# A change to a kernel

A Trainium2 kernel in raw Bass. Each change is traced through the code before it is run; then its result is given, and at the end why.

## The inputs

From the reference program:

~~~python
D_MODEL = 1024
BATCH = 1
SEQ = 256
DEPTH = 2
N_MEM = 256
A_HEADS = 4
A_QK_DIM = 64
A_V_DIM = 2 * A_QK_DIM
A_QK_COLS = A_HEADS * 2 * A_QK_DIM
A_WIDTH = A_HEADS * A_V_DIM
POOL_WINDOWS = (2, 4, 8, 16)
POOL_GROUPS = len(POOL_WINDOWS)
POOL_GROUP_DIM = (D_MODEL // 2) // POOL_GROUPS
POOL_WIDTH = POOL_GROUPS * POOL_GROUP_DIM
EVEN_IN = 2 * A_QK_COLS + A_WIDTH + POOL_WIDTH
EVEN_MIX = A_WIDTH + POOL_WIDTH
CONV_WIDTH = 3
CONV_DIM = D_MODEL
X_HEADS = 4
X_HEAD_DIM = D_MODEL // X_HEADS
D_FF = 4 * D_MODEL
REL_BUCKETS = 32
REL_MAX_EXACT = REL_BUCKETS // 2
REL_MAX_DIST = 128
Q_BLOCK = 128
N_EVEN = (DEPTH + 1) // 2
N_ODD = DEPTH // 2
EPS = 1e-6
DEPTH_2 = 1
FOX_HEADS = 8
FOX_HEAD_DIM = 64
FOX_WIDTH = FOX_HEADS * FOX_HEAD_DIM
RET_HEADS = 4
RET_HEAD_DIM = 128
RET_WIDTH = RET_HEADS * RET_HEAD_DIM
MIX_WIDTH = FOX_WIDTH + RET_WIDTH
D_FF_2 = 4 * D_MODEL
RET_CHUNK = 128
ROPE_BASE = 10000.0
N_MOD = 6
IN_COLS = 4 * FOX_WIDTH + FOX_HEADS + 4 * RET_WIDTH
def setup_inputs(seed=0):
    out = dict(first_inputs(seed))
    for name, value in second_inputs(seed + 1).items():
        if name != "x":
            out[name + "_2"] = value
    return out
def setup_inputs(seed=0):
    import zlib
    import numpy as np
    out = dict(_drawn_inputs(seed))
    spreads = {}
    factors = {'mem_norm_g': 8.0,
     'norm_xattn_g': 8.0,
     'final_norm_g': 2.728,
     'lambda_q1': 8.0,
     'subln_g': 4.621,
     'q_norm_gain_2': 8.0,
     'k_norm_gain_2': 8.0,
     'fox_out_gain_2': 30.102,
     'ret_out_gain_2': 27.244}
    for name, (base, spread) in spreads.items():
        noise = np.random.default_rng([zlib.crc32(name.encode()), seed]).standard_normal(out[name].shape)
        drawn = base * np.exp(spread * noise) if base else spread * noise
        out[name] = __import__('jax').numpy.asarray(drawn.astype(out[name].dtype))
    for name, factor in factors.items():
        out[name] = (out[name] * factor).astype(out[name].dtype)
    return out
~~~

## The kernel

This version passes the check below. Parts that the changes do not touch are left out, as marked.

~~~python
from contextlib import ExitStack
import math
import numpy as np
import concourse.bass as bass
from concourse import mybir
F32 = mybir.dt.float32
F32R = mybir.dt.float32r
BF16 = mybir.dt.bfloat16
ALU = mybir.AluOpType
ACT = mybir.ActivationFunctionType
AX_X = mybir.AxisListType.X
P = 128
D = 1024
S = 256
T = S // P
KC = D // P
NB = 512
HC = KC // 2
HALF = HC * NB
RING = 4
# ... lines 21 to 64 left out
UNIT = {}
# ... lines 66 to 68 left out
    UNIT[_name] = len(UNITS)
# ... lines 70 to 75 left out
ORDER = []
# ... lines 77 to 84 left out
POS = {half: p for p, half in enumerate(ORDER)}
# ... lines 86 to 90 left out
class Signal:
    def __init__(self, sem, labels):
        self.sem = sem
# ... lines 94 to 96 left out
    def at(self, label):
        return self.sem, self.value[label]
    def up(self, label):
        assert self.order[self.raised] == label, (self.order[self.raised], label)
        self.raised += 1
        return self.sem, 1
def constants():
# ... lines 104 to 126 left out
    decay = np.where(diff[:, None, :] >= 0,
# ... lines 128 to 141 left out
def program(nc, ctx, d, out):
    def sb(name, shape, dt=F32):
        return ctx.enter_context(nc.sbuf_tensor(name, shape, dt))
    def sem(name):
        return ctx.enter_context(nc.semaphore(name))
    def signal(name, labels):
        return Signal(sem(name), labels)
    raw = sb("raw", [P, RING, HC, NB])
    hi = sb("hi", [P, RING, HC, NB], F32R)
    lo = sb("lo", [P, RING, HC, NB], F32R)
    xt = sb("xt", [P, KC, 2, S], F32R)
    xt_hi, xt_lo = xt[:, :, 0, :], xt[:, :, 1, :]
    yt_hi = sb("yt_hi", [P, KC, S], F32R)
    yt_lo = sb("yt_lo", [P, KC, S], F32R)
    with nc.sbuf_tensor("mt", [P, KC, 2, S], F32R) as mt:
# ... lines 157 to 162 left out
    ident = sb("ident", [P, P])
# ... lines 164 to 175 left out
    lam = sb("lam", [P, 8])
# ... lines 177 to 181 left out
    gain_col, q_scale = sb("gain_col", [P, KC]), sb("q_scale", [P, T])
    ps = ctx.enter_context(nc.psum_tensor("ps", [P, 8, NB], F32))
# ... lines 184 to 191 left out
    def cut(ap, a):
        return ap.rearrange("p (a b) -> p a b", a=a)
# ... lines 194 to 199 left out
    kv_k, kv_v = w(5120, KC, S), w(7168, T, D)
# ... lines 201 to 203 left out
    gain, gain_rows = w(9216, D), w(9216, P)[0:KC]
    pool_t, a_t = w(10240, 4, S), w(10240, 2, 4, P)
    bucket_m, rel, bias_row = w(10368, 384), w(10752, 4), w(10756, 384)
    diff_o, diff_sq = w(0, 4, S), w(1024, 4, S)
    cq_t, p_t = w(0, KC, S), w(2048, 2, 4, P)
# ... lines 209 to 233 left out
    rq_t, rk_t, rv_nat = w(5120, 4, S), w(6144, 4, S), w(7168, T, NB)
    ret_p, decay_m = w(2048, 4, S + P), w(1024, 4, S)
    gate_m_row, scale_f_row, shift_f_row, gate_f_row = w(0, D), w(10240, D), w(4096, D), w(7168, D)
    gated = w(5120, 2 * T, NB)
    mod_dram = nc.dram_tensor("mod_rows", (48, P), F32, kind="Internal").ap()
    def mod_row(n):
        return bass.AP(tensor=mod_dram.tensor, offset=n * D, ap=[[0, P], [1, D]])
# ... lines 241 to 253 stand in the diff
    bias_stored, out_stored = sem("bias_stored"), sem("out_stored")
    stat_tiles = [(n, t) for n in STATS for t in range(T)]
    norm_tiles = [(n, t) for n in NORMS for t in range(T)]
    EARLY = [("mix0", t) for t in range(T)] + [("mem", t) for t in range(T)]
    SQ_ORDER = []
    for _n in STATS:
        if _n not in ("final", "mix2"):
            SQ_ORDER += [(_n, t, b) for t in range(T) for b in range(2)]
    ROOT_ORDER = [(n, t) for n, t, b in SQ_ORDER if b == 1]
    squares = signal("squares_summed", SQ_ORDER)
    mean_done = signal("mean_done", [x for x in ROOT_ORDER if x[0] != "mlp2"])
# ... lines 265 to 271 stand in the diff
    set_up = sem("constants_set")
    bias_masked = signal("bias_masked", [0, 1])
    pool_y_ready = signal("pool_y_ready", [0, 1])
    YT = [("pool", 0), ("pool", 1), ("diff", 0), ("diff", 1), ("conv", 0), ("conv", 1)]
    yt_ready = signal("yt_ready", YT)
    yt_hi_ready = signal("yt_hi_ready", YT[0:4] + [("x0", hd) for hd in range(4)] + YT[4:6]
                         + [("x1", hd) for hd in range(4)]
# ... lines 279 to 281 left out
    GROUPS = [(name, g) for name in ("d", "x0", "x1") for g in range(4)]
# ... lines 283 to 305 left out
    mod_turned, mod_stored = signal("mod_turned", [0, 1]), sem("mod_stored")
# ... lines 307 to 334 left out
    fill_count = [0] * 8
    def fill(label):
        return fills[label][1]
    def read(label):
        n, _, k = fills[label]
        return freed[n], k
    def free(label):
# ... lines 342 to 349 stand in the diff
    for _u in range(NU):
        name = NAME[_u]
        if (name in ("q0", "q1")
                or (name == "conv" and (_u - UNIT["conv"]) % 3 == 0)
                or (name in ("mlp0", "mlp1", "mlp2") and (_u - UNIT[name]) % 4 < 2
                    and (int(name[3]), (_u - UNIT[name]) // 4, (_u - UNIT[name]) % 4) not in BY_TILE)):
            MERGED.append(_u)
# ... lines 357 to 361 left out
    def _(pe):
        XT, YT_, MT = (xt_hi, xt_lo, xt), (yt_hi, yt_lo), (mt_hi, mt_lo, mt)
        def claim(n, label):
            if claims[n]:
                pe.wait_ge(freed[n], claims[n])
            claims[n] += 1
            fills[label] = (n, None, claims[n])
            return ps[:, n, :]
        def filled_by(mm, label):
            n, _, k = fills[label]
            fill_count[n] += 1
            fills[label] = (n, (filled[n], fill_count[n]), k)
            mm.then_inc(filled[n], 1)
        def used(mm, u, b, label=None):
            p = POS[(u, b)]
            mm.then_inc(half_used, 1)
            if label is not None:
                n, _, k = fills[label]
                fills[label] = (n, (half_used, p + 1), k)
        def need(u, b):
            pe.wait_ge(lo_ready, split_count(POS[(u, b)]))
# ... lines 383 to 385 left out
        def unit_w(u, x, banks, waits=((), ()), hooks={}):
            for b in range(2):
                slot = POS[(u, b)] % RING
                for j in range(4):
# ... lines 390 to 394 left out
                    if b == 0 and j % 2 == 0:
                        claim(banks[j // 2], ("u", u, j // 2))
                    o = ps[:, banks[j // 2], (j % 2) * S:(j % 2 + 1) * S]
                    for k in range(HC):
                        c = b * HC + k
                        for n, (xs, ws) in enumerate(((x[0], hi), (x[0], lo), (x[1], hi))):
                            mm = pe.matmul(o, ws[:, slot, k, j * P:(j + 1) * P], xs[:, c, :],
                                           start=(c == 0 and n == 0 and j % 2 == 0),
                                           stop=(c == KC - 1 and n == 2), skip_group_check=True)
                    if b == 1 and j == 1:
                        filled_by(mm, ("u", u, 0))
                used(mm, u, b, ("u", u, 1) if b else None)
        def unit_m(u, x, banks, waits=((), ()), hooks={}):
            for b in range(2):
                slot = POS[(u, b)] % RING
                for j in range(4):
# ... lines 411 to 415 left out
                    if b == 0:
                        claim(banks[j], ("u", u, j))
# ... lines 418 to 428 left out
        def tile_half(u, b, x, t, n, first, last, hooks={}, key=None, lower=None):
            slot = POS[(u, b)] % RING
            for k in range(HC):
                if key + (k,) in hooks:
                    hooks[key + (k,)]()
                c = b * HC + k
                for i, (xs, ws) in enumerate(((x[0], hi), (x[0], lo), (x[1], hi))):
                    if lower is not None and k == 0 and i == 2:
                        pe.wait_ge(*lower)
                    mm = pe.matmul(ps[:, n, :], xs[:, c, t * P:(t + 1) * P], ws[:, slot, k, :],
                                   start=(first and k == 0 and i == 0), stop=(last and k == HC - 1 and i == 2),
                                   skip_group_check=True)
            return mm
# ... lines 442 to 458 left out
        def pair(u, waits=((), ()), hooks={}, first=True, last=True):
# ... lines 460 to 469 left out
            for t in range(T):
                for n in range(2):
# ... lines 472 to 476 left out
                    mm = tile_half(u + n, 1, YT_, t, 2 * t + n, False, last, hooks, (1, n, t))
                    if last:
                        fills["u", u + n, t] = (2 * t + n, None, claims[2 * t + n])
                    if t == 0 and last:
                        filled_by(mm, ("u", u + n, t))
                    if t == 1:
                        used(mm, u + n, 1, ("u", u + n, t) if last else None)
        def transposes(n, t):
            pe.wait_ge(*normed.at((n, t)))
            for j in range(2):
                o = claim(turn_bank(t, j), (n, t, j))
                for k in range(HC):
                    c = j * HC + k
                    mm = pe.transpose(o[:, k * P:(k + 1) * P], hn[:, t, c * P:(c + 1) * P], ident[:, :])
                filled_by(mm, (n, t, j))
        def transposes_by_half(n, t):
            for j in range(2):
                pe.wait_ge(*rows_ready.at((n, t, j)))
                o = claim(turn_bank(t, j), (n, t, j))
                for k in range(HC):
                    c = j * HC + k
                    mm = pe.transpose(o[:, k * P:(k + 1) * P], hn[:, t, c * P:(c + 1) * P], ident[:, :])
                filled_by(mm, (n, t, j))
# ... lines 500 to 507 left out
        def turn_probs(grp, e, heads, tiles, part=0, n=6):
            o = claim(n, ("t", grp, part))
            for i, (a, b) in enumerate([(a, b) for a in heads for b in tiles]):
                mm = pe.transpose(o[:, i * P:(i + 1) * P], e[:, a, b * P:(b + 1) * P], ident[:, :])
            filled_by(mm, ("t", grp, part))
        def head_sums(name, halves, sq):
            pe.wait_ge(set_up, 4)
            pe.wait_ge(*hsq.at(name))
            o = claim(4, ("h", name))
            n = halves.shape[1]
            for t in range(T):
                for c in range(4):
                    mm = pe.matmul(o[:, (4 * t + c) * n:(4 * t + c + 1) * n],
                                   sq[:, c, t * P:(t + 1) * P], halves, start=True, stop=True,
                                   skip_group_check=True)
            filled_by(mm, ("h", name))
        def head_back(name, wide=None):
            pe.wait_ge(*hinverse.at(name))
            for b in range(2):
                o = claim(4 + b, ("b", name, b))
                for c in (2 * b, 2 * b + 1):
                    for t in range(T):
# ... lines 530 to 532 left out
                        mm = pe.matmul(o[:, (c % 2) * S + t * P:(c % 2) * S + (t + 1) * P],
                                       r, ident[:, :], start=True, stop=True, skip_group_check=True)
                filled_by(mm, ("b", name, b))
        def mod_turn(n, b):
            def run():
                pe.wait_ge(*mod_ready.at(n))
                o = claim(b, ("mod", n))
                filled_by(pe.transpose(o[0:24, 0:P], mod[:, 24 * n:24 * n + 24], ident[:, :]), ("mod", n))
# ... lines 541 to 561 stand in the diff
                pe.wait_ge(*rstd_done.at(("mix0", t)))
                c = stat_tiles.index(("mix0", t))
                mm = pe.matmul(o[:, t * P:(t + 1) * P], rstd[:, c:c + 1].to_broadcast((P, P)), ident[:, :],
                               start=True, stop=True, skip_group_check=True)
            filled_by(mm, "key_scale")
        pe.wait_ge(loaded["ident"], 16)
        pe.wait_ge(loaded["gain_mix0"], 16)
# ... lines 569 to 592 stand in the diff
        evicted(UNIT["l0_u"])
        for g in range(4):
            n = g // 2
            if g % 2 == 0:
                claim(4 + n, ("pool_t", n))
            for t in range(T):
                mm = pe.matmul(ps[:, 4 + n, (g % 2) * S + t * P:(g % 2 + 1) * S], u_nat[:, t, g * P:(g + 1) * P],
                               pool_m[:, t, g, t * P:], start=(t == 0), stop=(t == T - 1), skip_group_check=True)
            if g % 2 == 1:
                filled_by(mm, ("pool_t", n))
        def pooled():
            for g in range(4):
                n = g // 2
                if g % 2 == 0:
                    pe.wait_ge(*read(("pool_t", n)))
                    claim(6 + n, ("pool_y", n))
                mm = pe.matmul(ps[:, 6 + n, (g % 2) * S:(g % 2 + 1) * S], pool_w[:, g, :], pool_t[:, g, :],
                               start=True, stop=True, skip_group_check=True)
                if g % 2 == 1:
                    filled_by(mm, ("pool_y", n))
        unit_x(UNIT["l0_v"], XT, (2, 3),
               hooks={(0, 1): turn("mem")[0], (1, 0): turn("mem")[1], (1, 1): pooled})
        evicted(UNIT["l0_q"])
        evicted(UNIT["l0_k"])
        def diff_scores(g):
            def run():
                hg, qt = g // 2, g % 2
                nk = P * (qt + 1)
                for s in range(2):
                    o = claim(4 + s, ("s", ("d", g), s))
                    r = slice(64 * s, 64 * s + 64)
                    for a in range(2):
                        mm = pe.matmul(o[:, a * S:a * S + nk], q_t[r, 2 * hg + a, qt * P:(qt + 1) * P],
                                       k_t[r, 2 * hg + a, 0:nk], start=True, stop=True, skip_group_check=True)
                    filled_by(mm, ("s", ("d", g), s))
# ... lines 628 to 633 left out
        def diff_values(g):
            def run():
# ... lines 636 to 639 left out
                if qt == 0:
                    claim(7, ("o", ("d", hg)))
                for a in range(2):
                    for kt in range(qt + 1):
                        mm = pe.matmul(ps[:, 7, a * S + qt * P:a * S + (qt + 1) * P],
                                       v_nat[:, kt, (2 * hg + a) * P:(2 * hg + a + 1) * P],
                                       a_t[:, g % 2, a * (qt + 1) + kt, :],
                                       start=(kt == 0), stop=(kt == qt), skip_group_check=True)
                if qt == 1:
                    filled_by(mm, ("o", ("d", hg)))
# ... lines 650 to 652 left out
        unit_w(kv0, MT, (0, 1), split("mem"), {(0, 2): diff_scores(1), (1, 1): diff_turn(0)})
# ... lines 654 to 772 left out
        def forget_sums():
            pe.wait_ge(loaded["const2"], 16)
# ... lines 775 to 822 left out
        def fox_turned(n, b):
            def run():
# ... lines 825 to 827 left out
                for k in range(4):
# ... lines 829 to 833 left out
                    mm = pe.transpose(o[:, k * P:(k + 1) * P], src, ident[:, :])
                filled_by(mm, ("et", n))
            return run
        def fox_values(qt, b):
            def run():
# ... lines 839 to 842 left out
                o = claim(b, ("no", "fo", qt))
                for hd in range(8):
                    for kt in range(qt + 1):
                        p = e_t0[:, hd, :] if qt == 0 else e_t1[:, 2 * hd + kt, :]
                        mm = pe.matmul(o[:, hd * 64:(hd + 1) * 64], p, fv_nat[:, kt, hd * 64:(hd + 1) * 64],
                                       start=(kt == 0), stop=(kt == qt), skip_group_check=True)
                filled_by(mm, ("no", "fo", qt))
            return run
        def nat_turned(label, ready, src, t, b):
            def run():
                pe.wait_ge(*ready)
                o = claim(b, label)
                for k in range(4):
                    mm = pe.transpose(o[:, k * P:(k + 1) * P], src[:, t, k * P:(k + 1) * P], ident[:, :])
                filled_by(mm, label)
            return run
        unit_x(UNIT["rk"], XT, (0, 1), hooks={(0, 0): together(fox_turned(0, 6), fox_turned(1, 7)),
# ... lines 860 to 863 left out
        unit_x(UNIT["rv"], XT, (2, 3), hooks={(0, 0): fox_turned(5, 6), (0, 1): fox_values(1, 7), (1, 0): mod_turn(1, 6),
                                              (1, 1): together(*rq_turned)})
        def ret_scores(a):
            def run():
# ... lines 868 to 870 left out
                o = claim(4 + a, ("rs", a))
                pe.matmul(o[:, 0:S], rk_t[:, a, 0:P], rq_t[:, a, :], start=True, stop=True, skip_group_check=True)
                filled_by(pe.matmul(o[:, S:S + P], rk_t[:, a, P:S], rq_t[:, a, P:S], start=True, stop=True,
                                    skip_group_check=True), ("rs", a))
            return run
        unit_x(UNIT["fog"], XT, (0, 1), hooks={(0, 1): together(*rk_turned), (1, 0): together(ret_scores(0), ret_scores(1)),
                                               (1, 1): together(ret_scores(2), ret_scores(3))})
        def ret_values(qt, b):
            def run():
                for t in range(qt + 1):
                    pe.wait_ge(*read(("u", UNIT["rv"], t)))
                o = claim(b, ("no", "ro", qt))
                for a in range(4):
                    pe.wait_ge(*decayed.at((a, 1)))
                    for kt in range(qt + 1):
                        p = ret_p[:, a, qt * P:(qt + 1) * P] if kt == 0 else ret_p[:, a, S:S + P]
                        mm = pe.matmul(o[:, a * P:(a + 1) * P], p, rv_nat[:, kt, a * P:(a + 1) * P],
                                       start=(kt == 0), stop=(kt == qt), skip_group_check=True)
                filled_by(mm, ("no", "ro", qt))
# ... lines 890 to 892 left out
        unit_x(UNIT["rg"], XT, (2, 3), hooks={(0, 1): together(ret_values(0, 4), ret_values(1, 5)),
                                              (1, 0): mixed_turned["fo", 0], (1, 1): mixed_turned["fo", 1]})
        def late_heads(t):
            return lambda: pe.wait_ge(*read(("mixed", "ro", t)))
        pair(UNIT["out2"], ((read(("mixed", "fo", 0)), read(("mixed", "fo", 1))), ()),
             {(0, 0, 1): mixed_turned["ro", 0], (0, 1, 0): mixed_turned["ro", 1],
              (1, 0, 0): late_heads(0), (1, 0, 1): late_heads(1),
              (1, 1, 1, 3): lambda: transposes_by_half("mlp2", 0)})
# ... lines 901 to 914 stand in the diff
            if p == 6:
                sp.dma_start(flat(pool_w), d["pool_w"]).then_inc(loaded["pool"], 16)
                sp.dma_start(work[:, 5120:7168], d["pool"]).then_inc(loaded["pool"], 16)
            if p >= RING:
                sp.wait_ge(lo_ready, split_count(p - RING))
            sp.dma_start(raw[:, p % RING], d["weights"][2 * u + b]).then_inc(landed[p % RING], 16)
        last = UNIT["mlp2"] + 14
        for t in range(T):
            for n in range(2):
                sp.wait_ge(*read(("u", last + n, t)))
                blk = slice(n * NB, (n + 1) * NB)
                sp.dma_start(out[t * P:(t + 1) * P, blk], h[:, t, blk]).then_inc(out_stored, 16)
        sp.wait_ge(out_stored, 64)
    @block.scalar
    def _(act):
        steps = [0]
        halves = [0]
        def step(ins):
            steps[0] += 1
            ins.then_inc(act_step, 1)
            act.wait_ge(act_step, steps[0])
        def landings(p):
# ... lines 937 to 951 stand in the diff
            act.wait_ge(landed[p % RING], 16 * landings(p))
            if p >= RING:
                act.wait_ge(half_used, p - RING + 1)
            if ORDER[p][0] - UNIT["out2"] in (0, 1):
                gains = "retg" if ORDER[p][1] else "foxg"
                for k in range(HC):
                    ins = act.activation(hi[:, p % RING, k], raw[:, p % RING, k], ACT.Copy, scale=col(gains, k))
                ins.then_inc(hi_ready, 1)
            elif ORDER[p][0] in QUERIES:
                act.activation(hi[:, p % RING], raw[:, p % RING], ACT.Copy, scale=1.0 / 16).then_inc(hi_ready, 1)
            else:
                act.activation(hi[:, p % RING], raw[:, p % RING], ACT.Copy).then_inc(hi_ready, 1)
        def hi_in_pieces(p, name):
# ... lines 965 to 968 left out
            act.activation(hi[:, p % RING, 0:2], raw[:, p % RING, 0:2], ACT.Copy).then_inc(*hi_piece.up(name))
            act.activation(hi[:, p % RING, 2:4], raw[:, p % RING, 2:4], ACT.Copy).then_inc(hi_ready, 1)
        def refill(u, b):
            if POS[(u, b)] + RING < NH:
                hi_half(POS[(u, b)] + RING)
        def copy0(u, dst, mid=None, scale=None):
# ... lines 975 to 980 left out
            (act.activation(dst, src, ACT.Copy) if scale is None else act.activation(dst, src, ACT.Copy, scale=scale))\
                .then_inc(*free(("u", u, 0)))
            refill(u, 1)
        def low_parts(u, dst, parts=range(2)):
            for n in parts:
# ... lines 986 to 989 left out
                act.activation(dst[:, 2 * n:2 * n + 2, :], ps[:, b0:b0 + 2, S:NB], ACT.Copy)\
# ... lines 991 to 998 left out
        def sum_squares(n, t, b, src):
            c = 2 * stat_tiles.index((n, t)) + b
            junk = late[:, (2 * t + b) * NB:(2 * t + b + 1) * NB] if n == "mlp2" else hn[:, t, b * NB:(b + 1) * NB]
            act.activation(junk, src[:, b * NB:(b + 1) * NB], ACT.Square, scale=1.0 / 32,
# ... lines 1003 to 1007 left out
        def turned_hi_part(n, t, j, dst):
            act.wait_ge(*fill((n, t, j)))
            act.activation(dst[:, j * HC:(j + 1) * HC, t * P:(t + 1) * P], cut(bank((n, t, j)), HC),
                           ACT.Copy).then_inc(*turned_hi.up((n, t, j)))
# ... lines 1012 to 1014 left out
        def keep_turned(grp, dst, part=0):
# ... lines 1016 to 1018 left out
            act.activation(dst, cut(bank(label), 4)[:, 0:n, :], ACT.Copy).then_inc(*free(label))
        def head_roots(name, n, width):
            act.wait_ge(*fill(("h", name)))
            act.activation(head_inv[:, 0:n], bank(("h", name))[:, 0:n], ACT.Sqrt, bias=eps[:, :], scale=1.0 / width)\
                .then_inc(*free(("h", name)))
        def mod_kept(n):
            act.wait_ge(*fill(("mod", n)))
            act.activation(mod_t[n], bank(("mod", n))[0:24, 0:P], ACT.Copy).then_inc(*free(("mod", n)))
        def split_hi(label, dst, src, *wait):
            act.wait_ge(*wait)
            act.activation(dst, src, ACT.Copy).then_inc(*yt_hi_ready.up(label))
        act.dma_start(ident[:, :], d["ident"]).then_inc(loaded["ident"], 16)
        act.dma_start(gain_rows, d["gains"][0].rearrange("(c p) -> c p", c=KC)).then_inc(loaded["gain_mix0"], 16)
        act.dma_start(bucket_m[0:BUCKETS, :], d["bucket"]).then_inc(loaded["rel"], 16)
        act.dma_start(rel[0:BUCKETS, :], d["rel_bias"]).then_inc(loaded["rel"], 16)
# ... lines 1034 to 1055 stand in the diff
        for pad in (ff_hi, ff_lo):
            act.activation(pad[:, 64:], ident[:, 0:120], ACT.Copy).then_inc(pad_set, 1)
        act.wait_ge(*lam_sums.at(1))
        for n in range(2):
            act.activation(lam[:, 2 + n:3 + n], lam[:, n:n + 1], ACT.Exp).then_inc(*lam_exp.up(n))
        first_rstd = stat_tiles.index(("mix0", 0))
        copy0(UNIT["l0_u"], u_nat[:, 0, :], lambda: act.wait_ge(*rstd_done.at(("mix0", 0))),
# ... lines 1063 to 1065 left out
        act.activation(key_scale, bank("key_scale")[:, 0:S], ACT.Copy).then_inc(*free("key_scale"))
        act.wait_ge(loaded["mem"], 32)
        for t in range(T):
            for b in range(2):
                sum_squares("mem", t, b, mem_rows[:, t, :])
        stream(UNIT["l0_k"])
        for b in range(2):
            act.wait_ge(*fill(("pool_t", b)))
            act.activation(pool_t[:, 2 * b:2 * b + 2, :], cut(bank(("pool_t", b)), 2), ACT.Copy)\
# ... lines 1075 to 1077 left out
        turned_hi_parts("mem", 0, mt_hi)
        turned_hi_parts("mem", 1, mt_hi)
        act.wait_ge(*fill(("u", UNIT["l0_v"], 0)))
        act.activation(v_nat[:, 0, :], bank(("u", UNIT["l0_v"], 0)), ACT.Copy,
                       scale=rstd[:, first_rstd:first_rstd + 1]).then_inc(*free(("u", UNIT["l0_v"], 0)))
        for b in range(2):
            label = ("pool_y", b)
            act.wait_ge(*fill(label))
            for a in range(2):
                g = 2 * b + a
                ins = act.activation(pool_y[:, g, :], cut(bank(label), 2)[:, a, :], ACT.Copy,
                                     scale=col("pool_scale", g))
            ins.then_inc(*free(label))
            split_hi(("pool", b), yt_hi[:, 2 * b:2 * b + 2, :], pool_y[:, 2 * b:2 * b + 2, :],
                     *read(label))
        def diff_exps(g):
# ... lines 1094 to 1096 left out
            for s in range(2):
                for a in range(2):
                    n = 4 * g + 2 * s + a
                    ins = act.activation(e[:, s, a, 0:nk], e[:, s, a, 0:nk], ACT.Exp, bias=shift[:, n:n + 1],
                                         accum_out=total[:, n:n + 1])
            ins.then_inc(*diff_exp.up(g))
        def diff_keep(g):
            keep_turned(("d", g), a_t[:, g % 2, 0:2 * (g % 2 + 1), :])
        def diff_out(hg):
            label = ("o", ("d", hg))
            act.wait_ge(*fill(label))
            act.activation(diff_o[:, 2 * hg:2 * hg + 2, :], cut(bank(label), 2), ACT.Copy).then_inc(*free(label))
# ... lines 1109 to 1122 left out
        act.activation(kv_k[:, 4:6, :], cut(bank(("u", kv0 + 1, 0)), 2), ACT.Copy).then_inc(*free(("u", kv0 + 1, 0)))
# ... lines 1124 to 1172 left out
        def cross(x):
            u, uo = UNIT["q" + x[1]], UNIT["o" + x[1]]
            def exps(hd):
                act.wait_ge(*shift_ready.at((x, hd)))
                e = cut(hn[:, hd // 2, (hd % 2) * NB:(hd % 2 + 1) * NB], 2)
                for t in range(T):
                    n = 2 * hd + t
                    ins = act.activation(e[:, t, :], cut(bank(("s", (x, hd))), 2)[:, t, :], ACT.Exp,
                                         bias=shift[:, n:n + 1], accum_out=total[:, n:n + 1])
                ins.then_inc(*free(("s", (x, hd))))
            def keep(hd):
                act.wait_ge(*fill(("t", (x, hd))))
                act.activation(p_t[:, hd % 2], cut(bank(("t", (x, hd))), 4), ACT.Copy).then_inc(*free(("t", (x, hd))))
# ... lines 1186 to 1247 left out
        act.wait_ge(loaded["ff"], 16)
        act.activation(ff_hi[:, 0:64], ff_raw, ACT.Copy).then_inc(*ff_hi_ready.up(0))
# ... lines 1250 to 1271 left out
        for t in range(T):
            act.wait_ge(*fin_r.at(("1", t)))
            act.activation(h[:, t, :], hgn[:, t, :], ACT.Copy, scale=rstd[:, 14 + t:15 + t]).then_inc(*h_scaled.up(t))
# ... lines 1275 to 1288 left out
        act.wait_ge(loaded["const2"], 16)
        act.wait_ge(*lf_step.at("a"))
        act.activation(lf_a[0:8], lf_a[0:8], ACT.Exp, scale=-1.0).then_inc(*lf_act.up("exp"))
        act.wait_ge(*lf_act.at("exp"))
        act.activation(lf_a[0:8], lf_a[0:8], ACT.Ln, bias=tri_m[0:8, P - 1:P]).then_inc(*lf_act.up("ln"))
        head_squares("fq", 0, ("u", UNIT["fq"], 0), 64)
        act.wait_ge(*fill("lf"))
        act.activation(lf_nat, bank("lf")[:, 0:16], ACT.Copy).then_inc(*free("lf"))
        head_squares("fq", 1, ("u", UNIT["fq"], 1), 64)
        refill(UNIT["fq"], 0)
        def aug_kept(t):
            act.wait_ge(*gk_ready.at(0))
            for i in range(2):
                label = ("aug", "fk", t, i)
                act.wait_ge(*fill(label))
                act.activation(fk_t[0:65, 4 * i:4 * i + 4, t * P:(t + 1) * P], cut(bank(label)[0:65], 4), ACT.Copy,
                               scale=gk[0:65, :]).then_inc(*free(label))
# ... lines 1306 to 1308 left out
        def tile_copy(u, t, dst):
            label = ("u", UNIT[u], t)
            act.wait_ge(*fill(label))
            act.activation(dst, bank(label), ACT.Copy).then_inc(*free(label))
        tile_copy("fv", 0, fv_nat[:, 0, :])
        def fox_exps(g):
# ... lines 1315 to 1317 left out
            for i, hd in enumerate(heads):
                n = 8 * qt + hd
                dst = e0[:, hd, :] if qt == 0 else (e1a if hd < 4 else e1b)[:, hd % 4, :]
                ins = act.activation(dst, bank(("fs", g))[:, i * nk:(i + 1) * nk], ACT.Exp, bias=shift[:, n:n + 1],
                                     accum_out=total[:, n:n + 1])
            ins.then_inc(*free(("fs", g)))
        def fox_kept(n):
# ... lines 1325 to 1327 left out
            act.activation(dst, cut(bank(label), 4), ACT.Copy).then_inc(*free(label))
# ... lines 1329 to 1349 left out
        def rope_kept(x, t, dst):
            label = ("rt", x, t)
            act.wait_ge(*fill(label))
            act.activation(dst[:, :, t * P:(t + 1) * P], cut(bank(label), 4), ACT.Copy).then_inc(*free(label))
# ... lines 1354 to 1382 left out
        hi_in_pieces(POS[(UNIT["mlp2"], 1)], "mlp2")
# ... lines 1384 to 1386 left out
    def _(dve):
        steps = [0]
        halves = [0]
        def step(ins, wait=True):
            steps[0] += 1
            ins.then_inc(vec_step, 1)
            if wait:
                dve.wait_ge(vec_step, steps[0])
        def lo_chunk(p, k):
# ... lines 1396 to 1410 stand in the diff
            dve.wait_ge(hi_ready, split_count(p))
            if ORDER[p][0] - UNIT["out2"] in (0, 1):
                gains = "retg" if ORDER[p][1] else "foxg"
                for k in range(HC):
                    ins = dve.scalar_tensor_tensor(lo[:, p % RING, k], raw[:, p % RING, k], col(gains, k),
                                                   hi[:, p % RING, k].bitcast(F32), ALU.mult, ALU.subtract)
                ins.then_inc(lo_ready, 1)
                return
            if ORDER[p][0] in QUERIES:
                dve.scalar_tensor_tensor(lo[:, p % RING], raw[:, p % RING], 1.0 / 16, hi[:, p % RING].bitcast(F32),
                                         ALU.mult, ALU.subtract).then_inc(lo_ready, 1)
                return
            dve.tensor_tensor(lo[:, p % RING], raw[:, p % RING], hi[:, p % RING].bitcast(F32), ALU.subtract)\
                .then_inc(lo_ready, 1)
        def refill(u, b):
            if POS[(u, b)] + RING < NH:
                lo_half(POS[(u, b)] + RING)
        def lo_piece(p, ks, name):
            assert p == halves[0]
            if ks[1] < HC:
# ... lines 1431 to 1434 left out
            k = slice(*ks)
            ins = dve.tensor_tensor(lo[:, p % RING, k], raw[:, p % RING, k], hi[:, p % RING, k].bitcast(F32),
                                    ALU.subtract)
            if ks[1] < HC:
                step(ins, wait=False)
            else:
                ins.then_inc(lo_ready, 1)
# ... lines 1442 to 1444 left out
        def copy1(u, dst, mid=None, scale=None):
# ... lines 1446 to 1451 left out
            (dve.tensor_copy(dst, src) if scale is None else dve.tensor_scalar(dst, src, scale, None, ALU.mult))\
# ... lines 1453 to 1463 left out
        def add_residual(u, n, t):
            blk = slice(n * NB, (n + 1) * NB)
# ... lines 1466 to 1473 left out
        def add_gated(u, n, t, name):
            blk = slice(n * NB, (n + 1) * NB)
            dve.wait_ge(*gated_done.at((name, t, n)))
            dve.tensor_tensor(h[:, t, blk], h[:, t, blk], gated[:, 2 * t + n, :], ALU.add).then_inc(*free(("u", u + n, t)))
        def scaled_row(n, t, src):
            c = stat_tiles.index((n, t))
            dve.wait_ge(*rstd_done.at((n, t)))
            if n == "mix0" or n == "mem" or n in GAINS:
# ... lines 1482 to 1484 left out
        def turned_lo_part(n, t, j, dst, upper):
            dve.wait_ge(*turned_hi.at((n, t, j)))
            part = (slice(None), slice(j * HC, (j + 1) * HC), slice(t * P, (t + 1) * P))
            dve.tensor_tensor(dst[part], cut(bank((n, t, j)), HC), upper[part].bitcast(F32),
                              ALU.subtract).then_inc(*free((n, t, j)))
# ... lines 1490 to 1492 left out
        def split_lo(label, part, src):
            dve.wait_ge(*yt_hi_ready.at(label))
            dve.tensor_tensor(yt_lo[part], src, yt_hi[part].bitcast(F32), ALU.subtract)\
# ... lines 1496 to 1499 left out
        def head_norm(name, x, gains, gate=None):
            for b in range(2):
                dve.wait_ge(*fill(("b", name, b)))
                for c in (2 * b, 2 * b + 1):
                    ins = dve.scalar_tensor_tensor(x[:, c, :], x[:, c, :], gains[c % len(gains)],
                                                   cut(bank(("b", name, b)), 2)[:, c % 2, :], ALU.mult, ALU.mult)
                    if c % 2 == 0:
                        step(ins, wait=False)
                ins.then_inc(*free(("b", name, b)))
            dve.wait_ge(*read(("b", name, 0)))
            dve.wait_ge(*read(("b", name, 1)))
            if gate is None:
                dve.engine_nop().then_inc(*hnormed.up(name))
            else:
                dve.tensor_tensor(x, x, gate, ALU.mult).then_inc(*hnormed.up(name))
# ... lines 1515 to 1528 stand in the diff
        dve.wait_ge(loaded["lam"], 16)
        for n in range(2):
            dve.tensor_tensor_reduce(lam_in[:, 2 * n, :], lam_in[:, 2 * n, :], lam_in[:, 2 * n + 1, :], 1.0, 0.0,
                                     ALU.mult, ALU.add, lam[:, n:n + 1]).then_inc(*lam_sums.up(n))
        step(dve.tensor_scalar(col("subln"), col("subln"), 1.0 - LAMBDA_INIT, None, ALU.mult), wait=False)
        step(dve.scalar_tensor_tensor(gk[:, :], col("qg"), 64.0 ** -0.5, col("kg"), ALU.mult, ALU.mult))
        dve.memset(gk[64:65, :], 1.0).then_inc(*gk_ready.up(0))
        b_forget = cols[:, COL["b_forget"]]
        dve.wait_ge(loaded["ident"], 16)
        dve.tensor_tensor_reduce(head_inv[:, 0:8], ident[:, 0:8], b_forget, 1.0, 0.0,
                                 ALU.mult, ALU.add, b_col[:, :]).then_inc(*b_col_ready.up(0))
        dve.wait_ge(*lam_exp.at(1))
        dve.scalar_tensor_tensor(lam[:, 4:5], lam[:, 3:4], -LAMBDA_INIT, lam[:, 2:3], ALU.add, ALU.subtract)\
            .then_inc(*lam_ready.up(0))
        first_rstd = stat_tiles.index(("mix0", 0))
        copy1(UNIT["l0_u"], u_nat[:, 1, :], lambda: dve.wait_ge(*rstd_done.at(("mix0", 1))),
              rstd[:, first_rstd + 1:first_rstd + 2])
        copy1(UNIT["l0_q"], q_t[:, 2:4, :])
        dve.wait_ge(*rstd_done.at(("mix0", 0)))
        dve.tensor_scalar(q_scale[:, :], rstd[:, first_rstd:first_rstd + T], 64.0 ** -0.5, None, ALU.mult)\
            .then_inc(*q_scaled.up(0))
        for t in range(T):
            scaled_row("mem", t, mem_rows)
# ... lines 1552 to 1560 left out
        turned_lo_parts("mem", 0, mt_lo, mt_hi)
        turned_lo_parts("mem", 1, mt_lo, mt_hi)
        for b in range(2):
            part = (slice(None), slice(2 * b, 2 * b + 2), slice(None))
# ... lines 1565 to 1568 left out
        def diff_logits(g):
# ... lines 1570 to 1572 left out
            bias = bias1 if qt else bias0
            for s in range(2):
# ... lines 1575 to 1578 left out
                dve.scalar_tensor_tensor(e[:, s, :, 0:nk], cut(bank(label), 2)[:, :, 0:nk], q_scale[:, qt:qt + 1],
                                         bias[:, 2 * hg:2 * hg + 2, 0:nk], ALU.mult, ALU.add)\
                    .then_inc(*free(label))
            cs = slice(4 * g, 4 * g + 4)
# ... lines 1583 to 1585 left out
        def diff_probs(g):
# ... lines 1587 to 1590 left out
            step(dve.tensor_scalar(inv[:, 4 * g + 2:4 * g + 4], inv[:, 4 * g + 2:4 * g + 4], lam[:, 4:5], None,
# ... lines 1592 to 1595 left out
            for a in range(2):
                ins = dve.scalar_tensor_tensor(e[:, 0, a, 0:nk], e[:, 1, a, 0:nk],
                                               inv[:, 4 * g + 2 + a:4 * g + 3 + a], e[:, 0, a, 0:nk],
                                               ALU.mult, ALU.add)
            ins.then_inc(*probs_ready.up(("d", g)))
# ... lines 1601 to 1606 left out
        label = ("u", UNIT["l0_v"], 1)
# ... lines 1608 to 1728 left out
        def cross(x):
# ... lines 1730 to 1735 left out
            def probs(hd):
# ... lines 1737 to 1739 left out
                for t in range(T):
                    ins = dve.tensor_scalar(e[:, t, :], e[:, t, :], inv[:, 2 * hd + t:2 * hd + t + 1], None, ALU.mult)
                    if t == 0:
                        step(ins, wait=False)
                ins.then_inc(*probs_ready.up((x, hd)))
# ... lines 1745 to 1768 left out
        def ada_columns(load):
            dve.wait_ge(ada_landed, 16 * (load + 1))
            for n in range(ADA_COLS):
                c = ADA_COLS * load + n
                ins = dve.tensor_tensor_reduce(ada[:, n, :], ada[:, n, :], c_act, 1.0, 0.0, ALU.mult, ALU.add,
                                               mod[:, c:c + 1])
            ins.then_inc(ada_used, 1)
# ... lines 1776 to 1819 left out
        for b in range(2):
# ... lines 1821 to 1834 left out
            for tap in range(3):
                for c in range(4):
                    wcol = col("conv", 8 * tap + 4 * b + c)
                    z = z_pad[:, c, tap:tap + S]
                    if tap == 0:
                        ins = dve.tensor_scalar(conv_y[:, c, :], z, wcol, None, ALU.mult)
                    else:
                        ins = dve.scalar_tensor_tensor(conv_y[:, c, :], z, wcol, conv_y[:, c, :], ALU.mult,
                                                       ALU.add)
                    step(ins, wait=(c == 3))
# ... lines 1845 to 1927 left out
        dve.wait_ge(*fill("ff"))
        dve.tensor_scalar(lf_z[0:8], bank("ff")[0:8, 0:S], b_col[0:8, :], None, ALU.add).then_inc(*free("ff"))
        dve.wait_ge(*read("ff"))
# ... lines 1931 to 1951 left out
        label = ("u", UNIT["fv"], 1)
# ... lines 1953 to 1994 left out
        label = ("u", UNIT["rv"], 1)
# ... lines 1996 to 1998 left out
        def decay(a):
# ... lines 2000 to 2018 left out
        dve.wait_ge(loaded["decay"], 16)
# ... lines 2020 to 2048 left out
    def _(gp):
# ... lines 2050 to 2070 left out
        gp.wait_ge(*read("bias_row"))
        gp.dma_start(row_dram, bias_row[0:4, :]).then_inc(bias_stored, 16)
        gp.dma_start(cols[:, :], d["cols"]).then_inc(loaded["consts"], 16)
        gp.dma_start(lam_in, d["lam"].to_broadcast((P, 4, 64))).then_inc(loaded["lam"], 16)
        for t in range(T):
            gp.dma_start(mem_rows[:, t, :], d["mem"][t * P:(t + 1) * P, :]).then_inc(loaded["mem"], 16)
# ... lines 2077 to 2083 left out
        gp.wait_ge(loaded["ident"], 16)
        gp.tensor_copy(ident_bf[:, :], ident[:, :]).then_inc(set_up, 1)
        roots("mem")
        gp.wait_ge(bias_stored, 32)
        for dst, offset, n in ((bias1, P - 1, S), (bias0, S - 1, P)):
            src = bass.AP(tensor=rows_dram.tensor, offset=offset, ap=[[383, P], [384 * P, 4], [1, n]])
            gp.dma_start(dst, src).then_inc(loaded["bias"], 16)
        next_gain("mem", "x0")
        gp.wait_ge(loaded["bias"], 32)
# ... lines 2093 to 2118 left out
        gp.dma_start(ff_raw, d["ff"].rearrange("p a b -> p (a b)")).then_inc(loaded["ff"], 16)
# ... lines 2120 to 2124 left out
        gp.dma_start(w(10240, 512), d["second"]).then_inc(loaded["const2"], 16)
# ... lines 2126 to 2160 left out
        gp.dma_start(flat(decay_m), d["decay"]).then_inc(loaded["decay"], 16)
# ... lines 2162 to 2178 left out
def kernel(**inputs):
# ... lines 2180 to 2183 left out
    weights = {"ab_in": a["ab_w_in"][0], "conv_in": a["conv_w_in"][0], "conv_out": a["conv_w_out"][0],
# ... lines 2185 to 2225 left out
~~~

## The check

Each version is built for the chip and then run in the instruction-level simulator with its race detector on. The run must end, and the outputs must be finite and agree with the reference within bounds. A version can fail by a data race, a semaphore race, a deadlock, NaN or inf, wrong values, a read of memory that it has not written, or a refusal by the build. The simulator fills memory that was never written with NaN and refuses most reads of bytes that still belong to an earlier tile.

## Change 1, to the kernel above

~~~diff
--- before.py
+++ after.py
@@ -241,13 +241,13 @@
     row_dram = nc.dram_tensor("bias_row_store", (4, 384), F32, kind="Internal").ap()
     rows_dram = nc.dram_tensor("bias_rows", (4, P, 384), F32, kind="Internal").ap()
     landed = [sem(f"half_landed{n}") for n in range(RING)]
-    chunk_landed = [sem(f"first_chunk_landed{n}") for n in range(2 * HC)]
+    chunk_landed = [sem(f"first_chunks_landed{n}") for n in range(HC)]
     hi_ready, lo_ready = sem("hi_ready"), sem("lo_ready")
     half_used = sem("half_used")
     filled = [sem(f"bank_filled{n}") for n in range(8)]
     freed = [sem(f"bank_freed{n}") for n in range(8)]
     ada_landed, ada_used = sem("ada_landed"), sem("ada_used")
-    loads = (["x0_0", "x0_1", "x1", "ident", "mem", "consts", "rel", "lam", "pool", "bias", "c", "ff", "const2", "decay",
+    loads = (["x0", "x1", "ident", "mem", "consts", "rel", "lam", "pool", "bias", "c", "ff", "const2", "decay",
               "scale_m", "shift_m", "gate_m", "scale_f", "shift_f", "gate_f"]
              + ["gain_" + g for g in GAINS])
     loaded = {name: sem("loaded_" + name) for name in loads}
@@ -265,7 +265,7 @@
     rstd_done = signal("rstd_done", ROOT_ORDER)
     normed = signal("normed", [x for x in norm_tiles if x[0] not in ("mix0", "mix2", "mlp2")])
     turned_hi = signal("transposed_hi", [(n, t, j) for n, t in norm_tiles if n != "mix0" for j in range(2)])
-    x_hi = signal("first_rows_hi", [(t, j, r) for j in range(2) for t in range(T) for r in range(2)])
+    x_hi = signal("first_rows_hi", range(HC))
     q_scaled = signal("query_scale", [0])
     pad_set = sem("pad_set")
     vec_step, act_step = sem("vector_step"), sem("scalar_step")
@@ -342,8 +342,6 @@
         return freed[fills[label][0]], 1
     def bank(label):
         return ps[:, fills[label][0], :]
-    def first_bank(t, j, r):
-        return 4 + 2 * j + r if t == 0 else 2 + 2 * j + r
     def turn_bank(t, j):
         return 4 + 2 * (T - 1 - t) + j
     MERGED = []
@@ -541,21 +539,36 @@
             return run
         def bias_rows():
             pe.wait_ge(loaded["rel"], 32)
-            o = claim(6, "bias_row")
+            o = claim(3, "bias_row")
             filled_by(pe.matmul(o[0:4, 0:384], rel[0:BUCKETS, :], bucket_m[0:BUCKETS, :], start=True, stop=True),
                       "bias_row")
-        def first_lo(k):
-            return lambda: pe.wait_ge(lo_ready, k + 1)
         def first_rows(t):
-            for j in range(2):
-                pe.wait_ge(loaded[f"x0_{j}" if t == 0 else "x1"], 16)
-                for r in range(2):
-                    label = ("mix0", t, j, r)
-                    o = claim(first_bank(t, j, r), label)
-                    for k in range(2):
-                        c = j * HC + 2 * r + k
-                        mm = pe.transpose(o[:, k * P:(k + 1) * P], h[:, t, c * P:(c + 1) * P], ident[:, :])
-                    filled_by(mm, label)
+            pe.wait_ge(loaded[f"x{t}"], 16)
+            for n in range(HC):
+                o = claim(4 + n, ("mix0", n)) if t == 0 else ps[:, 4 + n, :]
+                for k in range(2):
+                    c = 2 * n + k
+                    mm = pe.transpose(o[:, (2 * k + t) * P:(2 * k + t + 1) * P], h[:, t, c * P:(c + 1) * P],
+                                      ident[:, :])
+                if t == T - 1:
+                    filled_by(mm, ("mix0", n))
+        def first_unit(u):
+            for c in range(KC):
+                b, k = c // HC, c % HC
+                pe.wait_ge(lo_ready, c + 1)
+                if c % 2 == 0:
+                    pe.wait_ge(*read(("mix0", c // 2)))
+                for t in range(T):
+                    if c == 0:
+                        claim(t, ("u", u, t))
+                    for i, (xs, ws) in enumerate(((xt_hi, hi), (xt_hi, lo), (xt_lo, hi))):
+                        mm = pe.matmul(ps[:, t, :], xs[:, c, t * P:(t + 1) * P], ws[:, POS[(u, b)], k, :],
+                                       start=(c == 0 and i == 0), stop=(c == KC - 1 and i == 2),
+                                       skip_group_check=True)
+                    if c == KC - 1 and t == 0:
+                        filled_by(mm, ("u", u, 0))
+                if k == HC - 1:
+                    used(mm, u, b, ("u", u, 1) if b else None)
         def key_scales():
             o = claim(6, "key_scale")
             for t in range(T):
@@ -569,24 +582,9 @@
         o = claim(3, "gain_col")
         filled_by(pe.transpose(o[:, 0:KC], gain_rows, ident[0:KC, 0:KC]), "gain_col")
         first_rows(0)
-        u = UNIT["l0_u"]
-        for b in range(2):
-            if b == 1:
-                bias_rows()
-            for t in range(T):
-                if t == 1:
-                    if b == 0:
-                        first_rows(1)
-                    for r in range(2):
-                        pe.wait_ge(*read(("mix0", 1, b, r)))
-                if b == 0:
-                    claim(t, ("u", u, t))
-                mm = tile_half(u, b, XT, t, t, b == 0, b == 1,
-                               {(b, 0, k): first_lo(HC * b + k) for k in range(HC)}, (b, t))
-                if b == 1 and t == 0:
-                    filled_by(mm, ("u", u, 0))
-                if t == 1:
-                    used(mm, u, b, ("u", u, 1) if b else None)
+        bias_rows()
+        first_rows(1)
+        first_unit(UNIT["l0_u"])
         unit_w(UNIT["l0_q"], XT, (2, 3))
         unit_w(UNIT["l0_k"], XT, (0, 1), hooks={(0, 2): key_scales})
         pe.wait_ge(loaded["pool"], 32)
@@ -901,14 +899,12 @@
         mlp(2, "mlp2", by_tile=True)
     @block.sync
     def _(sp):
-        for j in range(2):
-            half = slice(j * NB, (j + 1) * NB)
-            sp.dma_start(h[:, 0, half], d["x"][0:P, half]).then_inc(loaded[f"x0_{j}"], 16)
+        for t in range(T):
+            sp.dma_start(h[:, t, :], d["x"][t * P:(t + 1) * P, :]).then_inc(loaded[f"x{t}"], 16)
         for p, (u, b) in enumerate(ORDER[0:2]):
-            if p == 1:
-                sp.dma_start(h[:, 1, :], d["x"][P:S, :]).then_inc(loaded["x1"], 16)
-            for k in range(HC):
-                sp.dma_start(raw[:, p, k], d["weights"][2 * u + b][:, k]).then_inc(chunk_landed[HC * p + k], 16)
+            for n in range(2):
+                ks = slice(2 * n, 2 * n + 2)
+                sp.dma_start(raw[:, p, ks], d["weights"][2 * u + b][:, ks]).then_inc(chunk_landed[2 * p + n], 16)
         for p, (u, b) in enumerate(ORDER):
             if p < 2:
                 continue
@@ -937,15 +933,15 @@
             return p // RING + (p % RING > 1)
         def hi_chunk(p, k):
             halves[0] = p + 1
-            act.wait_ge(chunk_landed[HC * p + k], 16)
+            act.wait_ge(chunk_landed[2 * p + k // 2], 16)
             act.activation(hi[:, p, k], raw[:, p, k], ACT.Copy).then_inc(hi_ready, 1)
-        def first_hi(t, j, r):
-            act.wait_ge(*fill(("mix0", t, j, r)))
+        def first_hi(n):
+            label = ("mix0", n)
+            act.wait_ge(*fill(label))
             for k in range(2):
-                c = j * HC + 2 * r + k
-                ins = act.activation(xt_hi[:, c, t * P:(t + 1) * P], bank(("mix0", t, j, r))[:, k * P:(k + 1) * P],
-                                     ACT.Copy, scale=gain_col[:, c:c + 1])
-            ins.then_inc(*x_hi.up((t, j, r)))
+                c = 2 * n + k
+                op = act.activation(xt_hi[:, c, :], cut(bank(label), 2)[:, k, :], ACT.Copy, scale=gain_col[:, c:c + 1])
+            op.then_inc(*x_hi.up(n))
         def hi_half(p):
             assert p == halves[0]
             halves[0] += 1
@@ -1034,22 +1030,19 @@
         act.wait_ge(*fill("gain_col"))
         act.activation(gain_col[:, :], bank("gain_col")[:, 0:KC], ACT.Copy).then_inc(*free("gain_col"))
         act.wait_ge(*read("gain_col"))
-        for p in range(2):
-            first_hi(0, p, 0)
-            hi_chunk(p, 0)
-            first_hi(0, p, 1)
-            for k in range(1, HC):
-                hi_chunk(p, k)
-            for r in range(2):
-                first_hi(1, p, r)
-        act.wait_ge(*fill("bias_row"))
-        act.activation(bias_row[0:4, :], bank("bias_row")[0:4, 0:384], ACT.Copy).then_inc(*free("bias_row"))
+        first_hi(0)
+        for c in range(KC):
+            hi_chunk(c // HC, c % HC)
+            if c == 0:
+                act.wait_ge(*fill("bias_row"))
+                act.activation(bias_row[0:4, :], bank("bias_row")[0:4, 0:384], ACT.Copy).then_inc(*free("bias_row"))
+            if c % 2 and c + 1 < KC:
+                first_hi((c + 1) // 2)
         for k in range(2, RING):
             hi_half(k)
         act.dma_start(gain, d["gains"][1:2, :].to_broadcast((P, D))).then_inc(loaded["gain_mem"], 16)
         for t in range(T):
-            for load in (("x0_0", "x0_1") if t == 0 else ("x1",)):
-                act.wait_ge(loaded[load], 16)
+            act.wait_ge(loaded[f"x{t}"], 16)
             for b in range(2):
                 sum_squares("mix0", t, b, h[:, t, :])
         act.wait_ge(loaded["ident"], 16)
@@ -1396,15 +1389,14 @@
             halves[0] = p + 1
             dve.wait_ge(hi_ready, HC * p + k + 1)
             dve.tensor_tensor(lo[:, p, k], raw[:, p, k], hi[:, p, k].bitcast(F32), ALU.subtract).then_inc(lo_ready, 1)
-        def first_lo(t, j, r):
-            dve.wait_ge(*x_hi.at((t, j, r)))
-            ts = slice(t * P, (t + 1) * P)
+        def first_lo(n):
+            label = ("mix0", n)
+            dve.wait_ge(*x_hi.at(n))
             for k in range(2):
-                c = j * HC + 2 * r + k
-                ins = dve.scalar_tensor_tensor(xt_lo[:, c, ts], bank(("mix0", t, j, r))[:, k * P:(k + 1) * P],
-                                               gain_col[:, c:c + 1], xt_hi[:, c, ts].bitcast(F32), ALU.mult,
-                                               ALU.subtract)
-            ins.then_inc(*free(("mix0", t, j, r)))
+                c = 2 * n + k
+                op = dve.scalar_tensor_tensor(xt_lo[:, c, :], cut(bank(label), 2)[:, k, :], gain_col[:, c:c + 1],
+                                              xt_hi[:, c, :].bitcast(F32), ALU.mult, ALU.subtract)
+            op.then_inc(*free(label))
         def lo_half(p):
             assert p == halves[0]
             halves[0] += 1
@@ -1515,14 +1507,11 @@
         def recip_total(first, n):
             cs = slice(first, first + n)
             step(dve.reciprocal(inv[:, cs], total[:, cs]))
-        for p in range(2):
-            first_lo(0, p, 0)
-            lo_chunk(p, 0)
-            first_lo(0, p, 1)
-            for k in range(1, HC):
-                lo_chunk(p, k)
-            for r in range(2):
-                first_lo(1, p, r)
+        first_lo(0)
+        for c in range(KC):
+            lo_chunk(c // HC, c % HC)
+            if c % 2 and c + 1 < KC:
+                first_lo((c + 1) // 2)
         for k in range(2, RING):
             lo_half(k)
         dve.wait_ge(loaded["consts"], 16)
~~~

### Trace

1. The hunks in order.
 - Semaphores: `chunk_landed` goes from 8 to 4; loads `x0_0`, `x0_1` become `x0`.
 - `x_hi` labels go from (t,j,r) to 0..3.
 - `first_bank` is removed.
 - PE: `bias_rows` moves from bank 6 to bank 3. `first_rows(t)` fills banks 4..7 with both row tiles. `first_unit` walks chunks with banks 0 and 1. The call order changes.
 - SP: two whole-row x loads, then four two-chunk weight loads.
 - ACT: `hi_chunk` wait index, `first_hi(n)`, the startup loop, the position of the bias_row copy, and the waits before `sum_squares`.
 - DVE: `first_lo(n)` and the startup loop.

2. Weight loads. SP issues `raw[:, p, ks]` with ks = 0:2 and 2:4, incrementing `chunk_landed[2 * p + n]` by 16. The later full load copies `d["weights"][2 * u + b]` into `raw[:, p % RING]`, so the source indexes as [P, 4, 512] and the slice shapes agree at [P, 2, 512]. Chunk (0,0) waits on semaphore 0, (0,3) on semaphore 1, (1,2) on semaphore 3 (2+1). Each semaphore has exactly one DMA and is waited at its full 16, which the Trainium skill's DMA page gives as the point at which all data has landed. DVE reads `raw` only after `hi_ready`, which follows the ACT wait. Closed.

3. x loads. `loaded["x0"]` and `loaded["x1"]` get 16 each from one DMA apiece. `first_rows(t)` waits `x{t}` before its transposes, and ACT waits `x{t}` before `sum_squares`. The old split had two semaphores for tile 0; both its printed waits are replaced. Every byte of `h` read is covered.

4. PSUM layout of the transposes. For n=0: t=0, k=0 writes columns 0:128; t=0, k=1 writes 256:384; t=1 writes 128:256 and 384:512. The reader `cut(bank(label), 2)[:, k, :]` takes 256 columns, tile 0 then tile 1, matching `xt_hi[:, c, :]` with S=256. For n=3, c is 6 and 7 in bank 7. Does the t=1 write destroy t=0 data? Clearing is of bits and not data by the Trainium skill's PSUM page, and each transpose covers its own columns, so the four blocks coexist.

5. Completion of both tiles. `filled_by` runs only at t=1, on the last transpose of each n. Tile 0 transposes precede on PE, whose matmuls complete in program order by the Trainium skill's TensorE page. `filled[4..7]` reach 1, and ACT's `fill(("mix0", n))` waits that. No ACT or DVE read touches these banks between the two passes, so the unclaimed t=1 write meets no reader. Closed.

6. Bank 3 reuse. `claim(3, "gain_col")` makes claims[3]=1. ACT copies it and increments `freed[3]` to 1. `claim(3, "bias_row")` waits `freed[3]>=1`, so PE does not overwrite while ACT reads. The bias fill is `filled[3]`=2, and ACT's free makes `freed[3]`=2. `unit_w(l0_q)` with banks (2, 3) claims 3 at j=2 and waits 2. Bank 2 has claims 0 and no prior user, since the old mix0 tile 1 use is gone. Banks 4 to 7 have one claim and one DVE free each, so `key_scales` on bank 6 waits `freed[6]>=1`. The counts follow from the Python tables. Gp's `read("bias_row")` becomes (`freed[3]`, 2), again from the table.

7. Could moving the bias row earlier deadlock? PE waits `loaded["rel"]` 32; both DMAs are issued by ACT before its first wait on gain_col. PE then proceeds to `first_rows(1)`. ACT is at `first_hi(0)`, needing only `filled[4]`=1 from PE, and after `hi_chunk(0,0)` takes the bias fill, already produced. PE's `first_rows(1)` waits no ACT event. No cycle appears. The copy's destination `bias_row`, words 10756 to 11140, is disjoint from `rel` and `bucket_m`, ending at 10756. Nothing printed writes or reads it before.

8. ACT and DVE order. ACT: hi 0 rows, chunk 0, bias, chunk 1, rows 1, chunks 2 and 3, rows 2, chunks 4 and 5, rows 3, chunks 6 and 7. At c=7 the guard `c + 1 < KC` stops. DVE runs the same order; `lo_chunk` waits `hi_ready` 1..8, each raised by one `hi_chunk`. `x_hi.up(n)` runs 0,1,2,3, matching `range(HC)`, so its assertion holds. `halves[0]` ends at 2 on both, as `hi_half(2)` and `lo_half(2)` assert. In these startup loops DVE never waits on an event ACT has behind a DVE wait.

9. Same-bank reads by two engines. ACT's last activation of n raises `x_hi`; DVE waits it, then reads bank 4+n. Both ACT activations complete first in the FIFO. ACT next reads bank 5+n, a different bank. PE is then in banks 0 and 1. Could ACT's bias read of bank 3 collide? PE writes bank 3 again only after `freed[3]>=2`. No collision.
   `gain_col` for DVE is ordered through `read("gain_col")` on ACT and then `x_hi`. DVE's operands are one PSUM tensor plus SBUF `xt_hi`, `gain_col`, all starting at partition 0 and legal.

10. `first_unit`. c=0: waits `lo_ready>=1` and `freed[4]>=1`, claims banks 0 and 1, starts with c=0, i=0 for each bank separately. c=3: waits `lo_ready>=4`; rows n=1 were waited at c=2; `used` for b=0 makes `half_used` 1. c=7: t=0 stop and `filled_by`, t=1 stop and `used`, so `("u", u, 1)` points at `half_used` 2. Interleaving two groups is safe because they lie in separate banks and each start clears only its own bank. Each bank gets 8 × 3 = 24 products per tile, the same terms as before in the same c order.
   `lo_ready>=c+1` implies `hi` and `lo` of that chunk; `freed[4+n]` implies both `xt` parts. ORDER's first two entries are left out, but the ACT and DVE chunks still serve slots 0 and 1, and the SP loop also takes `ORDER[0:2]`.

11. Removed waits. The old PE block waited on every mix0 free before finishing; the new one waits on n=0..3, covering both tiles, before `unit_w(l0_q)` reads XT. The old late bias claim on bank 6 has no remaining reader. `gain` DMA into 9216:10240 overlaps `gain_rows`, but ACT already waited the gain_col transpose. Closed.

12. Weighing. The riskiest new access is the unclaimed `first_rows(1)` write into banks 4..7 beside ACT's read; it is closed by `if t == T - 1: filled_by(mm, ("mix0", n))`. Next is the bank 3 reuse, closed by `pe.wait_ge(freed[n], claims[n])`. No fault was found in the printed lines, and the forecast is that the version passes.

Verdict before the run: it passes the check (chance of passing: 93 in 100).

### Result

The version passed the check. It also gave the right result on a Trainium2 chip.

## Why change 1 passed

A near version failed with a data race:

~~~text
PsumBankConflict: PSUM bank conflict (core 0): DVE READ(ps) and the earlier Activation READ(ps) both use PSUM bank 4, partitions 0-31, and nothing orders them: the earlier instruction is Activation instruction #7 and engine DVE is only synchronized with Activation instructions through #6.
Prior Instruction I-6967 : ACT Activation wait:S[bank_filled4]>=1 out=[dt.float32r@xt_set+512:[[4096, 128], [1, 256]]] in=[dt.float32@ps_set+2304:[[4096, 128], [1, 256]], 0, dt.float32@gain_col_set+1:[[8, 128], [1, 1]], 0] func=ActivationFunctionType.Copy  update:S[first_rows_hi]++1
[cut]
~~~

From that version to this one (the hunks that bear on the fault; one other is left out):

~~~diff
--- before.py
+++ after.py
@@ -266,5 +266,5 @@
     normed = signal("normed", [x for x in norm_tiles if x[0] not in ("mix0", "mix2", "mlp2")])
     turned_hi = signal("transposed_hi", [(n, t, j) for n, t in norm_tiles if n != "mix0" for j in range(2)])
-    x_hi, x_lo = signal("first_rows_hi", range(KC)), signal("first_rows_lo", range(0, KC, 2))
+    x_hi = signal("first_rows_hi", range(HC))
     q_scaled = signal("query_scale", [0])
     pad_set = sem("pad_set")
@@ -935,9 +936,11 @@
             act.wait_ge(chunk_landed[2 * p + k // 2], 16)
             act.activation(hi[:, p, k], raw[:, p, k], ACT.Copy).then_inc(hi_ready, 1)
-        def first_hi(c):
-            label = ("mix0", c // 2)
+        def first_hi(n):
+            label = ("mix0", n)
             act.wait_ge(*fill(label))
-            act.activation(xt_hi[:, c, :], cut(bank(label), 2)[:, c % 2, :], ACT.Copy, scale=gain_col[:, c:c + 1])\
-                .then_inc(*x_hi.up(c))
+            for k in range(2):
+                c = 2 * n + k
+                op = act.activation(xt_hi[:, c, :], cut(bank(label), 2)[:, k, :], ACT.Copy, scale=gain_col[:, c:c + 1])
+            op.then_inc(*x_hi.up(n))
         def hi_half(p):
             assert p == halves[0]
@@ -1029,5 +1032,4 @@
         act.wait_ge(*read("gain_col"))
         first_hi(0)
-        first_hi(1)
         for c in range(KC):
             hi_chunk(c // HC, c % HC)
@@ -1035,6 +1037,6 @@
                 act.wait_ge(*fill("bias_row"))
                 act.activation(bias_row[0:4, :], bank("bias_row")[0:4, 0:384], ACT.Copy).then_inc(*free("bias_row"))
-            if c + 2 < KC:
-                first_hi(c + 2)
+            if c % 2 and c + 1 < KC:
+                first_hi((c + 1) // 2)
         for k in range(2, RING):
             hi_half(k)
@@ -1388,10 +1390,12 @@
             dve.wait_ge(hi_ready, HC * p + k + 1)
             dve.tensor_tensor(lo[:, p, k], raw[:, p, k], hi[:, p, k].bitcast(F32), ALU.subtract).then_inc(lo_ready, 1)
-        def first_lo(c):
-            label = ("mix0", c // 2)
-            dve.wait_ge(*x_hi.at(c))
-            dve.scalar_tensor_tensor(xt_lo[:, c, :], cut(bank(label), 2)[:, c % 2, :], gain_col[:, c:c + 1],
-                                     xt_hi[:, c, :].bitcast(F32), ALU.mult, ALU.subtract)\
-                .then_inc(*(x_lo.up(c) if c % 2 == 0 else free(label)))
+        def first_lo(n):
+            label = ("mix0", n)
+            dve.wait_ge(*x_hi.at(n))
+            for k in range(2):
+                c = 2 * n + k
+                op = dve.scalar_tensor_tensor(xt_lo[:, c, :], cut(bank(label), 2)[:, k, :], gain_col[:, c:c + 1],
+                                              xt_hi[:, c, :].bitcast(F32), ALU.mult, ALU.subtract)
+            op.then_inc(*free(label))
         def lo_half(p):
             assert p == halves[0]
@@ -1505,9 +1509,8 @@
             step(dve.reciprocal(inv[:, cs], total[:, cs]))
         first_lo(0)
-        first_lo(1)
         for c in range(KC):
             lo_chunk(c // HC, c % HC)
-            if c + 2 < KC:
-                first_lo(c + 2)
+            if c % 2 and c + 1 < KC:
+                first_lo((c + 1) // 2)
         for k in range(2, RING):
             lo_half(k)
~~~

The version holds because ACT and DVE never read one of PSUM banks 4 to 7 at the same time. In `first_hi(n)` both activations on a bank run first, and only the last raises the signal: `op.then_inc(*x_hi.up(n))`. DVE's `first_lo(n)` starts with `dve.wait_ge(*x_hi.at(n))`, so its two reads of bank 4+n follow both ACT reads.

The near version raised `x_hi` once per chunk and called `first_hi(0)` then `first_hi(1)`, both on bank 4. The message's earlier read is ACT #7, with input `ps_set+2304` (4 × 512 + 256), scale `gain_col_set+1` and output `xt_set+512`. That is chunk 1. DVE was synchronised with ACT only through #6, which is likely the chunk 0 activation. The DVE read is likely `first_lo(0)`; the cut message does not print it.

The deciding rule comes from the message: two reads of one bank on the same partitions by different engines need an order. The Trainium skill's PSUM page agrees, disjoint columns included: ScalarE reads with VectorE reads in one bank and quadrant raised `PSUM_COLLISION` on 20 of 20 executes, with wrong data mostly. The near version on a chip: not run. This version was right on the chip.

The trace in hindsight. The forecast was right. Step 9 decided it: "ACT's last activation of n raises `x_hi`". Step 12 did not list this risk: it named only the unclaimed transpose write and the bank 3 reuse.

Step 9 is false in "ACT next reads bank 5+n": after n=0 it reads bank 3 (`bias_row`), and after n=3 there is no bank 8. It is also false in "PE is then in banks 0 and 1": once `filled[4]` rises, PE may still be writing banks 5 to 7 in `first_rows(1)`. Neither is bank 4.

Step 11 is false in "The old PE block waited on every mix0 free": it waited on 7 of 8, 4 by `read` and 3 by claims of banks 4, 5 and 6. Bank 7's `("mix0", 0, 1, 1)` was covered through `lo_ready`.

Step 10's slots rest on the left-out `ORDER`; the pass settles that doubt for the simulator, and the chip result agrees.

To carry over. When a hand-over between ScalarE and VectorE is regrouped, check that the signal rises only after the first engine's last access to that PSUM bank, reads and disjoint columns included.
